# A change to a kernel

A Trainium2 kernel in raw Bass. Each change is traced through the code before it is run; then its result is given, and at the end why.

## The inputs

From the reference program:

~~~python
D_MODEL = 2048
BATCH = 1
SEQ = 256
DEPTH = 1
N_META = 16
GRID_W = 64
C_HY = 1024
HY_ORDER = 2
HY_EMB = 33
HY_HID = 64
SHORT_K = 3
C_FN = 1024
FN_GROUPS = 4
C_NA = 1024
NA_HEADS = 16
NA_HEAD_DIM = C_NA // NA_HEADS
NA_KH_MAX = 8
NA_KW = 16
NA_QB = 16
NA_KU = 32
N_BRANCH = 3
EPS = 1e-6
NEG_INF = -1e30
SPLIT_SIZES = ((HY_ORDER + 1) * C_HY, C_HY, C_FN, C_FN, 3 * C_NA, C_NA, N_BRANCH * D_MODEL)
N_IN = sum(SPLIT_SIZES)
kernel_name = 'hybrid_hyena_fnet_natten_encoder'
_drawn_inputs = setup_inputs
def setup_inputs(seed: int = 0) -> dict:
    key = jax.random.key(seed)
    ks = jax.random.split(key, 24)
    def nrm(k, shape, std):
        return std * jax.random.normal(k, shape, jnp.float32)
    L = SEQ + N_META
    decay0 = jnp.linspace(math.log(1e-2) / 1.5, math.log(1e-2) / 0.3, C_HY, dtype=jnp.float32)
    return {
        'x': nrm(ks[0], (BATCH, SEQ, D_MODEL), 1.0),
        'meta_tokens': nrm(ks[1], (N_META, D_MODEL), 1.0),
        'norm_g': 1.0 + nrm(ks[2], (DEPTH, D_MODEL), 0.02),
        'w_in': nrm(ks[3], (DEPTH, D_MODEL, N_IN), D_MODEL ** -0.5),
        'hy_conv_w': nrm(ks[4], (DEPTH, SHORT_K, (HY_ORDER + 1) * C_HY), SHORT_K ** -0.5),
        'hy_conv_b': nrm(ks[5], (DEPTH, (HY_ORDER + 1) * C_HY), 0.02),
        'hy_flt_w1': nrm(ks[6], (DEPTH, HY_EMB, HY_HID), HY_EMB ** -0.5),
        'hy_flt_b1': nrm(ks[7], (DEPTH, HY_HID), 0.1),
        'hy_flt_w2': nrm(ks[8], (DEPTH, HY_HID, HY_HID), HY_HID ** -0.5),
        'hy_flt_b2': nrm(ks[9], (DEPTH, HY_HID), 0.1),
        'hy_flt_w3': nrm(ks[10], (DEPTH, HY_HID, HY_HID), HY_HID ** -0.5),
        'hy_flt_b3': nrm(ks[11], (DEPTH, HY_HID), 0.1),
        'hy_flt_w4': nrm(ks[12], (DEPTH, HY_HID, HY_ORDER * 2 * C_HY), 0.5 * L ** -0.5),
        'hy_flt_freq': 1.0 + nrm(ks[13], (DEPTH, HY_HID), 0.1),
        'hy_decay': jnp.broadcast_to(decay0, (DEPTH, HY_ORDER, 2, C_HY)) + nrm(ks[14], (DEPTH, HY_ORDER, 2, C_HY), 0.1),
        'hy_skip': nrm(ks[15], (DEPTH, HY_ORDER, C_HY), 0.5),
        'na_rpb': nrm(ks[16], (DEPTH, NA_HEADS, 2 * NA_KH_MAX - 1, 2 * NA_KW - 1), 0.1),
        'na_meta_bias': nrm(ks[17], (DEPTH, NA_HEADS, N_META), 0.1),
        'w_branch_a': nrm(ks[18], (DEPTH, C_HY, D_MODEL), C_HY ** -0.5),
        'w_branch_b': nrm(ks[19], (DEPTH, C_FN, D_MODEL), C_FN ** -0.5),
        'w_branch_c': nrm(ks[20], (DEPTH, C_NA, D_MODEL), C_NA ** -0.5),
        'w_out': nrm(ks[21], (DEPTH, D_MODEL, D_MODEL), D_MODEL ** -0.5),
        'final_g': 1.0 + nrm(ks[22], (D_MODEL,), 0.02),
    }
def setup_inputs(seed=0):
    import zlib
    import numpy as np
    out = dict(_drawn_inputs(seed))
    spreads = {}
    factors = {'norm_g': 4.802,
     'hy_conv_b': 3.776,
     'na_rpb': 50.936,
     'na_meta_bias': 173.157,
     'final_g': 22.656}
    for name, (base, spread) in spreads.items():
        noise = np.random.default_rng([zlib.crc32(name.encode()), seed]).standard_normal(out[name].shape)
        drawn = base * np.exp(spread * noise) if base else spread * noise
        out[name] = jnp.asarray(drawn.astype(out[name].dtype))
    for name, factor in factors.items():
        out[name] = (out[name] * factor).astype(out[name].dtype)
    return out
~~~

## The kernel

This version passes the check below. Parts that the changes do not touch are left out, as marked.

~~~python
from contextlib import ExitStack
import math
import numpy as np
import concourse.bass as bass
from concourse import mybir
F32 = mybir.dt.float32
F32R = mybir.dt.float32r
ALU = mybir.AluOpType
ACT = mybir.ActivationFunctionType
D = 2048
L = 272
NM = 16
NG = L - NM
# ... lines 14 to 21 left out
HC = HEADS // CH
# ... lines 23 to 57 left out
    before = 2 + c * NBLK + BLOCK_AT[name] + 1
# ... lines 59 to 99 left out
    te, to, tr = slice(NM, NM + 128), slice(NM + 128, L), slice(0, NM)
# ... lines 101 to 138 left out
def build(nc, x, meta, w_stream, filt_in, sym_in, fch_in, ftok_in, net_in, negt_in, mask_in, ident_in, params_in, w4,
# ... lines 140 to 188 left out
    pT_lo = place("pT_lo", [128, 2, NG], F32R)
# ... lines 190 to 194 left out
    hm = place("hm", [128, 2, CC])
    at[0] = attn_end
    x1 = place("x1", [128, 2, L])
    x2_at = at[0]
    x2 = place("x2", [128, 2, L])
    x2_end = at[0]
    at[0] = x2_at
    sd = place("sd", [128, 2, CC])
    at[0] = x2_end
    o = place("o", [128, 2, NG])
    ystage = place("ystage", [128, 2, NG])
    fold_at = at[0]
    folded = place("folded", [128, 2, L])
    fold_end = at[0]
    at[0] = fold_at
    v = place("v", [128, 2, L])
    at[0] = fold_end
    xin_at = at[0]
    y_hi = place("y_hi", [128, 3, 2, CC], F32R)
    y_lo = place("y_lo", [128, 2, 2, CC], F32R)
    p2_hi, p2_lo = (a[:, :, :, :].rearrange("p t r n -> p t (r n)")[:, :, 0:2 * FK] for a in (y_hi, y_lo))
    qk_at = at[0]
    q_two = place("q_two", [128, HC, NG], F32R)
    k_hi = place("k_hi", [128, HC, L + NM], F32R)
    k_lo = place("k_lo", [128, HC, L + NM], F32R)
    qk_end = at[0]
    at[0] = qk_at
    fi_hi = place("fi_hi", [128, 2, L], F32R)
    fi_lo = place("fi_lo", [128, 2, L], F32R)
    fi = place("fi", [128, 2, L])
    gate = place("gate", [128, 2, NG])
    at[0] += 128
    envel = place("envel", [128, 2, 2, CC])
    assert at[0] <= qk_end
    at[0] = qk_end
    u = place("u", [128, 2, L])
    prod = place("prod", [128, 3, 2, CC])
    extra = place("extra", [128, 2, CC])
    at[0] = xin_at
    xin = place("xin", [128, 3, D])
    at[0] = attn_at
    net = place("net", [128, 3 * HID + 4 + L])
    mlpw, zt = net[:, 0:3 * HID + 4], net[0:EMB, 3 * HID + 4:]
    red = place("red", [128, 4, HL])
    hid = place("hid", [128, HL])
    assert at[0] <= attn_end
    at[0] = mix_at
    m_hi = place("m_hi", [128, KT, NG], F32R)
    m_lo = place("m_lo", [128, KT, NG], F32R)
    m_end = at[0]
    at[0] = mix_at
    y_raw = place("y_raw", [128, 3, 2 * CH * NG])
    at[0] = m_end
    yb_hi = place("yb_hi", [128, 3, 2 * CH, NG], F32R)
    yb_lo = place("yb_lo", [128, 3, 2 * CH, NG], F32R)
    mgate = place("mgate", [128, 2, 2, WB])
    msum = place("msum", [128, 2, WB])
    mterm = place("mterm", [128, 2, WB])
    xg_hi = place("xg_hi", [128, KT, NG], F32R)
    at[0] = xn_at
    xg_lo = place("xg_lo", [128, KT, NG], F32R)
    at[0] = xn_at
    h = place("h", [128, 2, D])
    fg = place("fg", [128, D])
    at[0] = m_end
    hg = place("hg", [128, 2, D])
    fsq = place("fsq", [128, 2, JW])
    fjunk = place("fjunk", [128, 2, D])
    CW, CB, SK, NGC = 0, 72, 96, 112
    with ExitStack() as ctx:
        ps = ctx.enter_context(nc.psum_tensor("ps", [128, 8, 512], F32))
        def sem(name):
            return ctx.enter_context(nc.semaphore(name))
        w_landed = [sem(f"w_landed{i}") for i in range(4)]
        hi_done = sem("hi_done")
        lo_done = sem("lo_done")
        half_used = sem("half_used")
        out_mm = sem("out_mm")
        mt_mm = sem("mt_mm")
        x_landed = [sem(f"x_landed{i}") for i in range(3)]
# ... lines 275 to 280 stand in the diff
        ident_landed = sem("ident_landed")
        small_landed = sem("small_landed")
        table_landed = {n: sem(f"{n}_landed") for n in ("filt", "sym", "fch", "ftok")}
        mask_landed = sem("mask_landed")
        w4_landed = sem("w4_landed")
        dec_landed = sem("dec_landed")
        hid_hi = sem("hid_hi")
        hid_done = sem("hid_done")
        w4hi_done = sem("w4hi_done")
        w4lo_done = sem("w4lo_done")
        mlp_mm = sem("mlp_mm")
        mlp_red = sem("mlp_red")
        mlp_sin = sem("mlp_sin")
        x_sq = sem("x_sq")
        eps_set = sem("eps_set")
        x_std = sem("x_std")
        x_rstd = sem("x_rstd")
        x_scaled = sem("x_scaled")
        x1_scaled = sem("x1_scaled")
        xt_mm = sem("xt_mm")
        xt_hi = sem("xt_hi")
        xt_lo = sem("xt_lo")
        dec_abs = sem("dec_abs")
        env_done = sem("env_done")
        h4_mm = sem("h4_mm")
        h4_read = sem("h4_read")
        sd_zeroed = sem("sd_zeroed")
        sd_done = sem("sd_done")
        sdhi_done = sem("sdhi_done")
        sdlo_done = sem("sdlo_done")
        kx_mm = sem("kx_mm")
        ky_mm = sem("ky_mm")
        kf_mm = sem("kf_mm")
        kx_evac = sem("kx_evac")
        kf_half = sem("kf_half")
        kf_evac = sem("kf_evac")
        k_done = sem("k_done")
        khi_done = sem("khi_done")
        a_ev = sem("a_ev")
        proj_read = sem("proj_read")
        t_mm = sem("t_mm")
        t_hi = sem("t_hi")
        t_lo = sem("t_lo")
        fwd_mm = sem("fwd_mm")
        fx_half = sem("fx_half")
        y_full = sem("y_full")
        yhi_done = sem("yhi_done")
        ylo_done = sem("ylo_done")
        inv_mm = sem("inv_mm")
        fold_done = sem("fold_done")
        unfolded = sem("unfolded")
        s_mm = sem("s_mm")
        smax_done = sem("smax_done")
        exp_done = sem("exp_done")
        p_done = sem("p_done")
        pt_mm = sem("pt_mm")
        pt_hi = sem("pt_hi")
        pt_lo = sem("pt_lo")
        pv_mm = sem("pv_mm")
        o_half = sem("o_half")
        o_done = sem("o_done")
        fi_done = sem("fi_done")
        fihi_done = sem("fihi_done")
        n1_mm = sem("n1_mm")
        n1_hi = sem("n1_hi")
        n1_lo = sem("n1_lo")
        n2_mm = sem("n2_mm")
        ya_done = sem("ya_done")
        yb_done = sem("yb_done")
        yc_done = sem("yc_done")
        y_written = sem("y_written")
        b_landed = sem("b_landed")
        b_ready = sem("b_ready")
        y_landed = [sem(f"y_landed{i}") for i in range(3)]
        bhi_done = sem("bhi_done")
        blo_done = sem("blo_done")
        gate_done = sem("gate_done")
        br_read = sem("br_read")
        msum_done = sem("msum_done")
        mhi_done = sem("mhi_done")
        mlo_done = sem("mlo_done")
        xg_done = sem("xg_done")
        h_landed = sem("h_landed")
        h_sum = sem("h_sum")
        hg_done = sem("hg_done")
        f_sq = sem("f_sq")
        f_var = sem("f_var")
        f_std = sem("f_std")
        f_rstd = sem("f_rstd")
        f_done = sem("f_done")
        f1_done = sem("f1_done")
        out_written = sem("out_written")
        pool_link = sem("pool_link")
        zeroed = sem("zeroed")
        dve_link = sem("dve_link")
        block = ctx.enter_context(nc.Block())
        SMALL = 10
        @block.sync
        def _(sp):
            sp.dma_start(xin[0:32, 2, :], meta).then_inc(x_landed[2], 16)
            sp.dma_start(xin[:, 0, :], x[0:128, :]).then_inc(x_landed[0], 16)
            sp.dma_start(xin[:, 1, :], x[128:256, :]).then_inc(x_landed[1], 16)
            sp.dma_start(ident[:, :], ident_in).then_inc(ident_landed, 16)
            sp.dma_start(net[0:HID, :], net_in).then_inc(first_landed, 16)
            sp.dma_start(net[HID:128, 0:3 * HID + 4], net_in[:, 0:3 * HID + 4]).then_inc(first_landed, 16)
            sp.dma_start(raw[:, 0, 0:1024], w_stream[0][:, 0:1024]).then_inc(half_landed, 16)
            sp.dma_start(raw[:, 0, 1024:2048], w_stream[0][:, 1024:2048]).then_inc(w_landed[0], 16)
            for w in range(1, 4):
                sp.dma_start(raw[:, w, :], w_stream[w]).then_inc(w_landed[w], 16)
            for w in range(4, NW):
                sp.wait_ge(half_used, 2 * (w - 3))
                sp.dma_start(raw[:, w % 4, :], w_stream[w]).then_inc(w_landed[w % 4], 16)
            sp.wait_ge(f_done, 1)
            sp.dma_start(out[0:128, :], hg[:, 0, :]).then_inc(out_written, 16)
            sp.wait_ge(f_done, 2)
            sp.dma_start(out[128:256, 0:D // 2], hg[:, 1, 0:D // 2]).then_inc(out_written, 16)
# ... lines 397 to 402 stand in the diff
            pool.dma_start(params[:, :], params_in).then_inc(small_landed, 16)
            pool.dma_start(negt[:, :], negt_in).then_inc(small_landed, 16)
            pool.dma_start(mask[:, :], mask_in).then_inc(mask_landed, 16)
            def load_filter(g):
                if g:
                    pool.wait_ge(h4_mm, 3 * g)
                    pool.wait_ge(env_done, 3 * g)
                for rows in (slice(0, HID), slice(HID, 2 * HID)):
                    pool.dma_start(w4s[rows, :, :].rearrange("p d n -> p (d n)"), w4[g]).then_inc(w4_landed, 16)
                pool.dma_start(absd[:, :, :].rearrange("p d n -> p (d n)"),
                               decay[g].partition_broadcast(128)).then_inc(dec_landed, 16)
            for stacked in (sd_rest[0:STACK, :, :].rearrange("p d n -> p (d n)"), uT_hi[0:STACK, 2, :],
                            vT_rest[0:STACK, :], pT_rest[0:STACK, :]):
                nc.gpsimd.memset(stacked.bitcast(F32), 0.0).then_inc(zeroed, 1)
            def load_table(name, table, hi, lo, n):
                pool.dma_start(hi, table[:, 0:n]).then_inc(table_landed[name], 16)
                pool.dma_start(lo, table[:, n:]).then_inc(table_landed[name], 16)
            pool.wait_ge(x_landed[1], 16)
            load_filter(0)
            load_table("fch", fch_in, fch_hi[:, :, :].rearrange("p a n -> p (a n)"),
                       fch_lo[:, :, :].rearrange("p a n -> p (a n)"), 4 * FK)
            load_table("filt", filt_in, filt_hi[:, :], filt_lo[:, :], FWIDE)
            load_table("ftok", ftok_in, ftok_hi[:, :, :].rearrange("p a n -> p (a n)"),
                       ftok_lo[:, :, :].rearrange("p a n -> p (a n)"), 6 * NG)
            load_table("sym", sym_in, sym_hi[:, :], sym_lo[:, :], 8 * L + 10 * NM)
            pool.wait_ge(mask_landed, 16)
            def load_bias_rows(c):
                for s in range(2):
                    src = bass.AP(rpb.tensor, c * (HC * RPB_R * RPB_C) + ((5 - s) * RPB_C + KW - GRID_W),
                                  [[1, GRID_W], [RPB_R * RPB_C, HC], [1, RPB_W]])
                    pool.dma_start(rows_t[64 * s:64 * s + 64, :, :], src).then_inc(b_landed, 16)
                pool.dma_start(meta_t[:, :], mbias[bass.ds(c, 1), :].rearrange("a n -> (a n)").partition_broadcast(128)
                               ).then_inc(b_landed, 16)
            def make_bias(c):
                pool.wait_ge(b_landed, (c + 1) * 48)
                for hh in range(HC):
                    grid = bias_t[:, hh, NM:NM + 6 * GRID_W].rearrange("p (j k) -> p j k", j=6)
                    flat = rows_t[:, hh, :]
                    toeplitz = bass.AP(flat.tensor, flat.offset, [[flat.ap[0][0], 128], [RPB_C, 6], [1, GRID_W]])
                    msk = mask[:, :].rearrange("p (a k) -> p a k", a=1).broadcast_to([128, 6, GRID_W])
                    nc.gpsimd.tensor_tensor(grid, toeplitz, msk, ALU.add)
                for lo in (0, NM + 6 * GRID_W):
                    last = nc.gpsimd.tensor_copy(bias_t[:, :, lo:lo + NM], meta_t[:, :].rearrange("p (h m) -> p h m", h=HC))
                last.then_inc(b_ready, 1)
            def store_y(c, branch, done):
                pool.wait_ge(done, c + 1)
                pool.dma_start(y_dram[branch, :, bass.ds(c * 2, 2), :], ystage[:, :, :]).then_inc(y_written, 16)
            load_bias_rows(0)
            pool.wait_ge(xt_mm, KT)
            nc.gpsimd.memset(y_hi[0:STACK, 2, :, :].rearrange("p r n -> p (r n)").bitcast(F32), 0.0).then_inc(zeroed, 1)
            load_filter(1)
            pool.wait_ge(kx_mm, 1)
            make_bias(0)
            store_y(0, 1, yb_done)
            def load_y(b, written):
                pool.wait_ge(y_written, written)
                pool.dma_start(y_raw[:, PLACE[b], :], y_dram[BRANCHES[b]].rearrange("p k n -> p (k n)")).then_inc(y_landed[b], 16)
            for c in range(LAST):
                pool.wait_ge(b_ready, c + 1)
                load_bias_rows(c + 1)
                load_filter(2 * c + 2)
                pool.wait_ge(w4hi_done, 2 * c + 3)
                nc.gpsimd.tensor_tensor(w4_lo[:, :, :], w4s[:, :, :], w4_hi[:, :, :].bitcast(F32), ALU.subtract).then_inc(w4lo_done, 1)
                store_y(c, 0, ya_done)
                store_y(c, 2, yc_done)
                load_filter(2 * c + 3)
                store_y(c + 1, 1, yb_done)
                pool.wait_ge(smax_done, (c + 1) * HC)
                make_bias(c + 1)
            pool.wait_ge(n2_mm, CH)
            pool.wait_ge(h4_mm, 3 * NG_F)
            load_y(0, 16 * (3 * CH - 2))
            store_y(LAST, 0, ya_done)
            pool.wait_ge(inv_mm, 2 * CH)
            load_y(1, 16 * (3 * CH - 1))
            store_y(LAST, 2, yc_done)
            load_y(2, 16 * 3 * CH)
            pool.wait_ge(half_used, 2 * W3)
            for tt in range(2):
                pool.dma_start(h[:, tt, :], x[128 * tt:128 * tt + 128, :]).then_inc(h_landed, 16)
# ... lines 483 to 491 left out
        def _(pe):
            mm = nc.tensor.matmul
            def three(out_ap, a_hi, a_lo, b_hi, b_lo, first, last, skip=False):
                mm(out_ap, a_hi, b_hi, start=first, stop=False)
                mm(out_ap, a_hi, b_lo, start=False, stop=False)
                return mm(out_ap, a_lo, b_hi, start=False, stop=last)
            def stacked(out_ap, a, b, first, last):
                return mm(out_ap, a, b, start=first, stop=last)
            def mlp_matmul(layer):
# ... lines 501 to 504 left out
                for part in range(2):
                    rows = slice(HID * part, HID * part + HID)
                    if layer == 0:
                        ins = mm(ps[rows, 3, 0:HL], mlpw[0:EMB, 0:HID], zt[:, HL * part:HL * part + HL], start=True, stop=True)
                    else:
                        ins = mm(ps[rows, 3, 0:HL], mlpw[rows, HID * layer:HID * layer + HID], hid[rows, :], start=True, stop=True)
# ... lines 511 to 520 left out
            def make_h4(g, tt):
# ... lines 522 to 534 left out
                mm(out_ap, hid_s[:, p:p + n], w4_hi[:, :, :].rearrange("p d n -> p (d n)"), start=True, stop=False)
                mm(out_ap, hid_s[:, p:p + n], w4_lo[:, :, :].rearrange("p d n -> p (d n)"), start=False,
# ... lines 537 to 553 left out
            def filter_f(g):
                bank = 7
                pe.wait_ge(kx_evac, g + 1)
                for ri in range(2):
                    out_ap, wide_ap = (ps[0:n, bank, CC * ri:CC * ri + CC] for n in (NM, 3 * NM))
                    col, step = 512 + NM * ri, 4 * NM
                    mm(wide_ap, filt_hi[:, col:col + 3 * NM], sd_hi[:, 0, ri, :], start=True, stop=False)
                    mm(out_ap, filt_hi[:, col:col + NM], sd_lo[:, 0, ri, :], start=False, stop=False)
                    stacked(out_ap, filt_hi[0:STACK, FSTACK + col:FSTACK + col + NM], sd_rest[0:STACK, ri, :], False, False)
                    col += step
                    mm(out_ap, filt_hi[:, col:col + NM], sd_lo[:, 1, ri, :], start=False, stop=False)
                    last = mm(wide_ap, filt_hi[:, col:col + 3 * NM], sd_hi[:, 1, ri, :], start=False, stop=True)
# ... lines 566 to 606 left out
                    main, rest = L * ri + fp, (5 + ri) * L + fp
                    three(out_ap, sym_hi[:, main:main + fn], sym_lo[:, main:main + fn], uT_hi[:, ri, :], uT_lo[:, ri, :],
                          True, False)
                    last = stacked(out_ap, sym_hi[0:STACK, rest:rest + fn], uT_hi[0:STACK, 2, :], False, True)
                last.then_inc(fwd_mm, 1)
            def forward_extra():
                for ri in range(2):
                    out_ap, wide_ap = (ps[0:n, 4, CC * ri:CC * ri + CC] for n in (NM, 3 * NM))
                    col, rest = 8 * L + NM * ri, 8 * L + 4 * NM + 3 * NM * ri
                    mm(wide_ap, sym_hi[:, col:col + 3 * NM], uT_hi[:, ri, :], start=True, stop=False)
                    mm(out_ap, sym_hi[:, col:col + NM], uT_lo[:, ri, :], start=False, stop=False)
                    last = stacked(wide_ap, sym_hi[0:STACK, rest:rest + 3 * NM], uT_hi[0:STACK, 2, :], False, True)
                last.then_inc(fwd_mm, 1)
            def inverse():
                for i in range(2):
                    chans = slice(128 * i, 128 * i + 128)
                    even, odd = ps[:, 4 + i, 0:HL], ps[:, 4 + i, L:L + HL]
                    for f in range(2):
                        back = 2 * L + 3 * HL * f
                        mm(ps[:, 4 + i, 0:L], y_hi[:, f, 0, chans], sym_hi[:, back:back + L], start=f == 0, stop=False)
                        mm(even, y_lo[:, f, 0, chans], sym_hi[:, back:back + HL], start=False, stop=False)
                    stacked(even, y_hi[0:STACK, 2, 0, chans], sym_hi[0:STACK, 7 * L:7 * L + HL], False, True)
                    for f in range(2):
                        back, low = 3 * L + 3 * HL * f, 2 * L + HL * f
                        three(odd, y_hi[:, f, 1, chans], y_lo[:, f, 1, chans], sym_hi[:, back:back + HL],
                              sym_lo[:, low:low + HL], f == 0, False)
                    last = stacked(odd, y_hi[0:STACK, 2, 1, chans], sym_hi[0:STACK, 7 * L + HL:8 * L], False, True)
                last.then_inc(inv_mm, 1)
            def scores(hh):
                for a in range(2):
                    ks = slice(NM, NM + L) if a == 0 else slice(0, L)
                    q_both = q_two[:, hh, 128 * a:128 * a + 128]
                    mm(ps[:, 6 + a, 0:L], q_both, k_hi[:, hh, ks], start=True, stop=False)
                    last = mm(ps[:, 6 + a, 0:L], q_both, k_lo[:, hh, ks], start=False, stop=True)
                last.then_inc(s_mm, 1)
            def turn_p():
                for a in range(2):
                    g0 = 0 if a == 0 else NM
                    m0 = NG if a == 0 else 0
                    for kt in range(2):
                        nc.tensor.transpose(ps[:, 6, NG * kt + 128 * a:NG * kt + 128 * a + 128],
                                            sco[:, a, g0 + 128 * kt:g0 + 128 * kt + 128], ident[:, :])
                    last = nc.tensor.transpose(ps[0:NM, 7, 128 * a:128 * a + 128], sco[:, a, m0:m0 + NM], ident[:, :])
                last.then_inc(pt_mm, 1)
            def attend(hh):
                out_ap = ps[:, 7, NG:2 * NG]
                first, second = (v_two[:, HC * t + hh, :] for t in range(2))
                mm(out_ap, first, pT_hi[:, 0, :], start=True, stop=False)
                mm(out_ap, first, pT_lo[:, 0, :], start=False, stop=False)
                mm(ps[0:64, 7, NG:2 * NG], vT_rest[0:STACK, 64 * hh:64 * hh + 64], pT_rest[0:STACK, :], start=False, stop=False)
                mm(out_ap, second, pT_hi[:, 1, :], start=False, stop=False)
                mm(out_ap, second, pT_lo[:, 1, :], start=False, stop=True).then_inc(pv_mm, 1)
            def fnet_channels(t, bank):
                p, n = TOK[t]
                cols = (slice(0, FK + 1), slice(FK - 1, 2 * FK), slice(0, 2 * FK))[t]
                for i in range(2):
                    last = three(ps[0:n, bank, cols], fi_hi[:, i, p:p + n], fi_lo[:, i, p:p + n], fch_hi[:, i, cols],
                                 fch_lo[:, i, cols], i == 0, i == 1)
                last.then_inc(n1_mm, 1)
            def fnet_tokens():
                for i in range(2):
                    out_ap = ps[:, 4, NG * i:NG * i + NG]
                    for ri in range(2):
                        tab = ri * (1 + i)
                        k0 = FK * ri + i
                        three(out_ap, p2_hi[:, ri, k0:k0 + 128], p2_lo[:, ri, k0:k0 + 128], ftok_hi[:, tab, :],
                              ftok_lo[:, tab, :], ri == 0, False)
                        last = stacked(out_ap, p2_hi[0:STACK, 2, k0:k0 + 128], ftok_hi[0:STACK, 3 + tab, :], False, ri == 1)
                last.then_inc(n2_mm, 1)
            def wide_slab(w, pair, a_hi, a_lo, k0, count, p0):
                for kh in range(2):
                    pe.wait_ge(lo_done, 2 * w + kh + 1)
                    for tt in range(2):
                        toks = slice(p0 + 128 * tt, p0 + 128 * tt + 128)
                        for kk in range(2):
                            k = k0 + 2 * kh + kk
                            cols = slice(WB * kk, WB * kk + WB)
                            last = three(ps[:, pair + tt, :], a_hi[:, k, toks], a_lo[:, k, toks], w_hi[:, w % 2, kh, cols],
                                         w_lo[:, w % 4, kh, cols], k == 0, k == count - 1)
                        if tt == 0 and w >= W3 and k == count - 1:
# ... lines 687 to 692 stand in the diff
            pe.wait_ge(x_scaled, 1)
            pe.wait_ge(x1_scaled, 1)
            turn_x(range(4))
            first_slabs()
            proj_half(2, 2, 0, NM, 0)
            pe.wait_ge(mlp_red, 3)
            proj_half(2, 2, 0, NM, 1)
            pe.wait_ge(hid_done, 1)
            make_h4(0, 0)
            make_h4(0, 1)
            proj_half(3, 2, 1, NM, 0)
            make_h4(0, 2)
            proj_half(3, 2, 1, NM, 1)
            pe.wait_ge(proj_read, 1)
            pe.wait_ge(table_landed["fch"], 32)
            fnet_channels(0, 4)
            fnet_channels(1, 5)
            for c in range(CH):
                for t in range(S1):
                    name, _, n = BLOCKS[t // 2]
                    if t % 2 == 0:
                        pe.wait_ge(proj_read, 1 + c * NBLK + t // 2 - (c == LAST and name == "fgate"))
                    if c == LAST and name in ("fin", "fgate"):
                        q = t - 14 if name == "fin" else t - 16
                        wide_slab(slab_of(c, t), PAIR["gate", 0, 0], xn_hi, xn_lo, 4 * q, KT, NM)
                    elif c == 0 and t == 0:
                        proj_half(EARLY, 0, 0, 0, 0)
                        pe.wait_ge(table_landed["filt"], 32)
                        filter_xy(0)
                        proj_half(EARLY, 0, 0, 0, 1)
                    else:
                        proj_slab(slab_of(c, t), 2 * (t // 2 % 2), t % 2, L - n)
                    if t == 0:
                        if c == 0:
                            pe.wait_ge(zeroed, 5)
                            pe.wait_ge(n1_lo, 1)
                            fnet_channels(2, 4)
                        filter_f(2 * c)
                    if t == 1:
                        if c == 0:
                            pe.wait_ge(table_landed["ftok"], 32)
                            pe.wait_ge(n1_lo, 3)
                            fnet_tokens()
                        make_h4(2 * c + 1, 0)
                        make_h4(2 * c + 1, 1)
                    if t == 2:
                        make_h4(2 * c + 1, 2)
                    if t == 4:
                        filter_xy(2 * c + 1)
                    if t == 5:
                        filter_f(2 * c + 1)
                    if t == 3:
                        pe.wait_ge(fold_done, c * 2 + 1)
                        pe.wait_ge(yb_done, c + 1)
                        if c == 0:
                            pe.wait_ge(table_landed["sym"], 32)
                        turn(folded, 4)
                    if t == 4:
                        pe.wait_ge(t_lo, c * 3 + 1)
                        forward(0, 4)
                        forward(1, 5)
                    if t == 5:
                        pe.wait_ge(y_full, c * 6 + 1)
                        forward_extra()
                    if t == 7:
                        pe.wait_ge(proj_read, blocks_read(c, "k"))
                        pe.wait_ge(k_done, 2 * c + 2)
                        pe.wait_ge(kf_evac, 2 * c + 2)
                        scores(0)
                    if t == 8:
                        pe.wait_ge(p_done, c * HC + 1)
                        turn_p()
                        pe.wait_ge(proj_read, blocks_read(c, "v"))
                        pe.wait_ge(y_full, c * 6 + 3)
                        turn(v, 4)
                    if t == 9:
                        pe.wait_ge(pt_lo, c * HC + 1)
                        scores(1)
                        pe.wait_ge(t_lo, c * 3 + 2)
                        pe.wait_ge(ylo_done, c * 6 + 3)
# ... lines 773 to 884 left out
        def _(act):
# ... lines 886 to 1014 left out
            def evac(c, name, b):
# ... lines 1016 to 1027 left out
                elif name == "q":
                    for hh in range(HC):
                        r = slice(64 * (hh % 2), 64 * (hh % 2) + 64)
                        ins = A(q_two[r, hh, :].rearrange("p (r n) -> p r n", r=4),
# ... lines 1032 to 1208 left out
        def _(dve):
# ... lines 1210 to 1390 left out
            def evac(c, name, b):
# ... lines 1392 to 1411 left out
                elif name == "q":
                    for hh in range(HC):
                        r, other = (slice(64 * ((hh + n) % 2), 64 * ((hh + n) % 2) + 64) for n in range(2))
                        ins = V.scalar_tensor_tensor(q_two[other, hh, :].rearrange("p (r n) -> p r n", r=4),
                                                     ps[r, bank + hh // 2, 0:NG].rearrange("p (r n) -> p r n", r=4)[:, :, ::-1], 0.125,
                                                     q_two[r, hh, :].rearrange("p (r n) -> p r n", r=4).bitcast(F32),
# ... lines 1418 to 1543 left out
            for c in range(0, CH):
                for t in range(S1):
# ... lines 1546 to 1583 left out
                    if t in (8, 10, 12):
                        turned(c * HC + (t - 6) // 2, pt_hi, pt_lo, pT_lo[:, :, :], pT_hi[:, :, :], pT_rest, 6, NG, 32)
# ... lines 1586 to 1604 left out
                    if t == 13:
                        crossed(2, 1, straight(c, 2, 1))
                        turned(c * HC + 4, pt_hi, pt_lo, pT_lo[:, :, :], pT_hi[:, :, :], pT_rest, 6, NG, 32)
# ... lines 1608 to 1734 left out
def kernel(x, meta_tokens, norm_g, w_in, hy_conv_w, hy_conv_b, hy_flt_w1, hy_flt_b1, hy_flt_w2, hy_flt_b2, hy_flt_w3,
# ... lines 1736 to 1743 left out
    arrays = {
# ... lines 1745 to 1754 left out
        "ident_in": ident,
# ... lines 1756 to 1770 left out
~~~

## The check

Each version is built for the chip and then run in the instruction-level simulator with its race detector on. The run must end, and the outputs must be finite and agree with the reference within bounds. A version can fail by a data race, a semaphore race, a deadlock, NaN or inf, wrong values, a read of memory that it has not written, or a refusal by the build. The simulator fills memory that was never written with NaN and refuses most reads of bytes that still belong to an earlier tile.

## Change 1, to the kernel above

~~~diff
--- before.py
+++ after.py
@@ -275,6 +275,7 @@
         first_landed = sem("first_landed")
         meta_scaled = sem("meta_scaled")
         meta_zeroed = sem("meta_zeroed")
+        spare_landed = sem("spare_landed")
         half_landed = sem("half_landed")
         later_hi = sem("later_hi")
         later_lo = sem("later_lo")
@@ -397,6 +398,7 @@
             sp.wait_ge(out_written, 48)
         @block.gpsimd
         def _(pool):
+            pool.dma_start(q_two[:, 0, 0:128], ident_in).then_inc(spare_landed, 16)
             for n, rows in enumerate((slice(32, 64), slice(64, 128))):
                 nc.gpsimd.memset(xin[rows, 2, :], 0.0).then_inc(meta_zeroed, 1)
                 pool.wait_ge(meta_zeroed, n + 1)
@@ -687,6 +689,9 @@
                             last.then_inc(out_mm, 1)
                     last.then_inc(half_used, 1)
             mlp_matmul(0)
+            pe.wait_ge(spare_landed, 16)
+            for n in range(14):
+                mm(ps[:, 2, 0:128], q_two[:, 0, 0:128], q_two[:, 0, 0:128], start=True, stop=True)
             pe.wait_ge(ident_landed, 16)
             pe.wait_ge(meta_zeroed, 2)
             pe.wait_ge(meta_scaled, 1)
~~~

### Trace

1. The hunks in order.
Hunk 1 adds the semaphore `spare_landed`.
Hunk 2 puts `pool.dma_start(q_two[:, 0, 0:128], ident_in)` first on the Pool queue, adding 16 to `spare_landed`.
Hunk 3 adds, on TensorE after `mlp_matmul(0)`, a wait for 16 and fourteen matmuls into `ps[:, 2, 0:128]`, with both operands `q_two[:, 0, 0:128]`.

2. Semaphore count. `spare_landed` has one increment of 16, one wait of 16 and no other user. The DMA sits at the head of the Pool queue and waits for nothing. `pe.wait_ge(spare_landed, 16)` is therefore met once all the data has landed, so neither a semaphore race nor a deadlock arises here.

3. Are the operands legal? `q_two` is `[128, HC, NG]` in F32R, so the slice is 128 by 128. As stationary operand it gives 128 output partitions, and as moving operand 128 columns. The output is 128 fp32 words, or 512 bytes, inside one 2 KiB bank. A float32r destination makes the DMA a casting one, and the Trainium skill's page on DMA allows a cast only when issued from GpSimd. This one is on `pool`. The declaration of `ident_in` is left out; its 128 columns fit the `ident[:, :]` used by 128-wide transposes. No refusal is visible.

4. Does bank 2 lose anything? The next printed user is `proj_half(2, 2, 0, NM, 0)`, later on the same TensorE queue. `mlp_matmul(0)` writes `ps[rows, 3, 0:HL]`, which is bank 3. The fourteen matmuls each use `start=True, stop=True` and nothing printed reads their result. The bodies of `turn_x` and `proj_half` are left out, but TensorE writes land in issue order. Among the printed lines, no other engine touches bank 2 this early.

5. Who else owns the bytes of `q_two` at the start? The placement runs `xin_at = at[0]`, then `y_hi` `[128, 3, 2, CC]`, `y_lo` `[128, 2, 2, CC]`, `qk_at = at[0]`, then `q_two`.
CC follows from `chans = slice(128 * i, 128 * i + 128)` for i = 0, 1 and from 1024 channels in chunks: CC = 256.
`y_hi` takes 1536 words per partition and `y_lo` 1024. Hence `q_two` starts 2560 words past `xin_at`.
With HC = 4 (`q_both` heads, 16 heads over 4 chunks) it takes 1024 words, up to 3584.
The written slice is words 2560 to 2687.

6. Later, `at[0] = xin_at` precedes `xin = place("xin", [128, 3, D])`. This covers words 0 to 6143, with row 0 at 0 to 2047, row 1 at 2048 to 4095 and row 2 at 4096 to 6143. Words 2560 to 2687 are thus `xin[:, 1, 512:640]`, on all 128 partitions.

7. Is that row in use at the same time? The third SP instruction is `sp.dma_start(xin[:, 1, :], x[128:256, :]).then_inc(x_landed[1], 16)`. It writes the same 128 words, waits for nothing, and nothing waits between it and the Pool DMA. Both are issued at kernel start, from different queues.
Could the queues order them? The DMA page says nothing orders DMAs across engines, and that only a wait on a full completion semaphore gives an order. `pool.wait_ge(x_landed[1], 16)` exists, but it stands after the spare DMA, before `load_filter(0)`. SP never waits on `spare_landed`. The two writes are unordered.

8. The TensorE reads touch the same words. `pe.wait_ge(spare_landed, 16)` orders them after the Pool write, but not after or before SP's write of `xin[:, 1, :]`. If the spare DMA lands last, token rows 128 to 255 carry identity columns in features 512 to 639, so the values would also be wrong. The readers of `xin` on engines other than TensorE do not wait, as far as the printed names show, on `spare_landed`.

9. The Pool neighbours after the new DMA are memsets of `xin[rows, 2, :]`, words 4096 and up. They do not touch the slice. Later true uses of `q_two` come after projections and overwrite it, so they add nothing.

10. Weighing. Semaphore counts, shapes and bank 2 hold. The buffer that seems spare lies under `xin` row 1, and an unordered DMA write against another DMA write exists on every schedule, at the first instructions. Wrong values are only a possible consequence, so they rank below it. The forecast is a data race between the Pool load of `q_two` and the SP load of `xin[:, 1, :]`.

Verdict before the run: it fails with a data race (chance of passing: 3 in 100).

### Result

The version failed with a data race.

~~~text
RaceCondition: Single-core race (core 0)
WRITE(xin_108) without proper synchronization with prior op WRITE(q_two_97) that updates spare_landed to 16, but this WRITE only waited on spare_landed >= 0. Both are SDMA packets (numbered per (queue, engine) ring, over the whole run, in the order their producers registered them): prior is packets on SWDGE queue 0 (qPoolDynamic) engines 0,1,2,3,4,5,6,7,8,9,10,11,12,13,14,15 (#0 on engine 0); current is packets on HWDGE queue of SP (qSPDynamicHW) engines 0,1,2,3,4,5,6,7,8,9,10,11,12,13,14,15 (#2 on engine 0): different DMA queues, and nothing but a waited semaphore orders packets across queues [cut]
Prior Instruction I-476 :  PL DMACopy out=[dt.float32r@q_two_97_set:[[1024, 128], [1, 128]]] in=[dt.float32@ident_in_set:[[128, 128], [1, 128]]] queue=qPoolDynamic mode=Copy oob_is_err=True cce_op=AluOpType.bypass single_packet=False ant_dge_precooked=False  update:S[spare_landed]+=16
Current Instruction I-132 :  SP DMACopy out=[dt.float32@xin_108_set+2048:[[6144, 128], [1, 2048]]] in=[dt.float32@x_set+262144:[[2048, 128], [1, 2048]]] queue=qSPDynamicHW mode=Copy oob_is_err=True cce_op=AluOpType.bypass single_packet=False ant_dge_precooked=True  update:S[x_landed1]+=16
~~~

## Trying a fix

Step 7 found it: `spare_landed` to 16 belongs to the prior Pool write of `q_two_97`; `x_landed1`, offset 2048, to SP's `xin_108` write, which waited for 0. The repair needs a source not under `xin`: `ident` already holds `ident_in`, so the borrowed load goes.

~~~diff
--- before.py
+++ after.py
@@ -276,5 +276,4 @@
         meta_scaled = sem("meta_scaled")
         meta_zeroed = sem("meta_zeroed")
-        spare_landed = sem("spare_landed")
         half_landed = sem("half_landed")
         later_hi = sem("later_hi")
@@ -399,5 +398,4 @@
         @block.gpsimd
         def _(pool):
-            pool.dma_start(q_two[:, 0, 0:128], ident_in).then_inc(spare_landed, 16)
             for n, rows in enumerate((slice(32, 64), slice(64, 128))):
                 nc.gpsimd.memset(xin[rows, 2, :], 0.0).then_inc(meta_zeroed, 1)
@@ -690,8 +688,7 @@
                     last.then_inc(half_used, 1)
             mlp_matmul(0)
-            pe.wait_ge(spare_landed, 16)
+            pe.wait_ge(ident_landed, 16)
             for n in range(14):
-                mm(ps[:, 2, 0:128], q_two[:, 0, 0:128], q_two[:, 0, 0:128], start=True, stop=True)
-            pe.wait_ge(ident_landed, 16)
+                mm(ps[:, 2, 0:128], ident[:, :], ident[:, :], start=True, stop=True)
             pe.wait_ge(meta_zeroed, 2)
             pe.wait_ge(meta_scaled, 1)
~~~

The fourteen matmuls stay ahead of the waits for scaled x, but read `ident` after its full count of 16, and no DMA writes under `xin` unordered. No space or semaphore is added. SP loads `ident` from float32 without a permitted cast, so both operands are likely float32, as in the matmuls of `mlp_matmul`. The remaining risk is an unseen early user of bank 2, which the race may have hidden; it looks small. Chance of passing: 94 in 100.

The patched version passed the check.

The pass confirms that the checker found no conflict in the fourteen matmuls on `ident` or in bank 2; the patched version was not run on a chip. The patch cures the fault by removing the unordered write. It gives up the separate load at the head of the Pool queue, so the matmuls now wait for SP's fourth load. The float32 dtype of `ident` was inferred, since its declaration is left out.

## Why change 1 failed

The rule that decides the case is that only a waited semaphore orders packets across queues. It stands in the message, and the Trainium skill's page on DMA agrees. Before the change, the printed start of the program had one load into row 1 of `xin` and no load into `q_two`, whose printed writers are the later `evac` calls.

A chip could be harmed too. If the Pool load lands last, identity values replace x in rows 128 to 255, features 512 to 639 (not run).

The trace in hindsight. The forecast was right. Steps 5 to 7 decided it: the borrowed words lie in row 1 of `xin`, and the two loads sit on different queues with no wait between them. The message bears out the sizes of `q_two` and `xin` and their overlap in row 1; the start at word 2560 comes from the placement lines.

Step 8, on the readers of `xin` and their waits, rests on left-out lines, as does step 4's claim about bank 2, which needs the bodies of `turn_x` and `proj_half`. The patched version still writes bank 2, so its pass settles that point for the checker. Step 3 is settled by the failing run instead: that version was built and simulated, and its message lists the copy from float32 to float32r. Step 8's matmul reads of `q_two` are not in the patched version, whose operands are `ident`.

To carry over. When an added early load borrows a buffer that is used only later, add up the placement offsets and list every instruction that reads or writes an aliasing buffer at that time. Two loads into the same words need the first one known complete, for instance by a wait on its full completion count, before the second is issued. A shared queue does not replace that wait, because a later write is not ordered after an earlier one there either.
